# A change to a kernel

A Trainium2 kernel in Tile for eight cores. Each change is traced through the code before it is run; then its result is given, and at the end why.

## The inputs

From the reference program:

~~~python
D_MODEL = 1024
BATCH = 1
SEQ = 512
DEPTH = 2
HEAD_DIM = 64
ROPE_THETA = 10000.0
NORM_EPS = 1e-6
PLE_DIM = 256
BLOCK = 128
A_HEADS = 8
IDX_HEADS = 8
IDX_DIM = 64
TOPK_MAX = 256
B_HEADS = 8
B_KV_HEADS = 2
B_WINDOW = 128
C_HEADS = 8
C_PATTERNS = ((128, 1), (512, 4), (2048, 16))
D_HEADS = 4
D_QK_DIM = 64
D_V_DIM = 128
A_WIDTH = A_HEADS * HEAD_DIM
B_WIDTH = B_HEADS * HEAD_DIM
C_WIDTH = C_HEADS * HEAD_DIM
D_WIDTH = D_HEADS * D_V_DIM
EVEN_SPLITS = (A_WIDTH, HEAD_DIM, HEAD_DIM, IDX_HEADS * IDX_DIM, IDX_DIM, IDX_HEADS, A_WIDTH,
               B_WIDTH, B_KV_HEADS * HEAD_DIM, B_KV_HEADS * HEAD_DIM, B_WIDTH)
ODD_SPLITS = (C_WIDTH, C_WIDTH, C_WIDTH, C_WIDTH,
              D_HEADS * 2 * D_QK_DIM, D_HEADS * 2 * D_QK_DIM, D_WIDTH, D_WIDTH)
kernel_name = 'hybrid_dsa_swa_dilated_diff_trunk'
~~~

The reference program's inputs, by name, type and shape, before any split over the cores:

~~~text
x: bfloat16 [1, 512, 1024]
p: bfloat16 [2, 1, 512, 256]
norm_gain: bfloat16 [2, 1024]
w_in_even: bfloat16 [1, 1024, 3016]
w_out_even: bfloat16 [1, 1024, 1024]
a_q_gain: bfloat16 [1, 64]
a_k_gain: bfloat16 [1, 64]
idx_k_gain: bfloat16 [1, 64]
b_q_gain: bfloat16 [1, 64]
b_k_gain: bfloat16 [1, 64]
b_sinks: bfloat16 [1, 8]
w_in_odd: bfloat16 [1, 1024, 4096]
w_out_odd: bfloat16 [1, 1024, 1024]
c_q_gain: bfloat16 [1, 64]
c_k_gain: bfloat16 [1, 64]
d_q_gain: bfloat16 [1, 64]
d_k_gain: bfloat16 [1, 64]
d_lambda_q1: bfloat16 [1, 64]
d_lambda_k1: bfloat16 [1, 64]
d_lambda_q2: bfloat16 [1, 64]
d_lambda_k2: bfloat16 [1, 64]
d_subln_gain: bfloat16 [1, 128]
ple_norm_gain: bfloat16 [2, 1024]
w_ple_gate: bfloat16 [2, 1024, 1024]
w_ple_proj: bfloat16 [2, 256, 1024]
~~~

## The kernel

This version passes the check below. Parts that the changes do not touch are left out, as marked.

~~~python
import math
import numpy as np
import concourse.bass as bass
from concourse import mybir
NCORE = 8
SEQ = 512
TOK = 64
EPS = 1e-6
NEG = -1e30
NIT = 9
WARM_TOPK = 2
WIQ_A = 4
WARM_POST = (16, 9)
LAMBDA_INIT = 0.8 - 0.6 * math.exp(-0.3)
AX = ("core_a", "core_b", "hbm")
def input_shard_spec():
    return {"x": (None, AX, None), "p": (None, None, AX, None)}
def _rope_tables():
    half = 32
    inv = 10000.0 ** (-np.arange(half, dtype=np.float64) / half)
    ang = np.arange(SEQ, dtype=np.float64)[:, None] * inv[None]
    c, s = np.cos(ang), np.sin(ang)
    return (
        np.concatenate([c, c], 1).astype(np.float32),
        np.concatenate([-s, s], 1).astype(np.float32),
    )
def _core_tables():
    cos, sin = _rope_tables()
    small = np.zeros((NCORE, 128, 133 + NIT), np.float32)
    big = np.zeros((NCORE, 128, 512 + 192), np.float32)
    keys = np.arange(SEQ)
    for r in range(NCORE):
        tok = r * TOK + np.arange(128) % TOK
        small[r, :, 0:64] = cos[tok]
        small[r, :, 64:128] = sin[tok]
        small[r, :, 128] = 1.0 - (r % 2)
        small[r, :, 129] = r % 2
        small[r, :, 130] = 1 + np.arange(128) // 64
        small[r, :, 131] = 3 + np.arange(128) // 64
        small[r, :, 133:] = 2.0 / 5.0 ** (1 + np.arange(NIT))
        big[r, :, 0:512] = np.where(keys[None] <= tok[:, None], 0.0, NEG)
        kpos = r * TOK - 128 + np.arange(192)
        d = tok[:, None] - kpos[None]
        ok = (d >= 0) & (d < 128) & (kpos[None] >= 0)
        big[r, :, 512:704] = np.where(ok, 0.0, NEG)
    return small, big
def _shared_tables():
    cos, sin = _rope_tables()
    bias = np.zeros((128, 1024), np.float32)
    q = np.arange(128)
    for pos in range(4):
        diff = 3 - pos
        d = diff * 128 + q[:, None] - q[None, :]
        cnt = (
            ((d >= 0) & (d <= 128)).astype(int)
            + ((d >= 0) & (d % 4 == 0)).astype(int)
            + ((d >= 0) & (d % 16 == 0)).astype(int)
        )
        bias[:, pos * 128 : (pos + 1) * 128] = np.where(
            cnt > 0, 8.0 * np.log(np.maximum(cnt, 1)), NEG
        )
        bias[:, 512 + pos * 128 : 512 + (pos + 1) * 128] = np.where(d >= 0, 0.0, NEG)
    rope = np.zeros((128, 2, 4, 64), np.float32)
    for t in range(4):
        rope[:, 0, t] = cos[t * 128 : (t + 1) * 128]
        rope[:, 1, t] = sin[t * 128 : (t + 1) * 128]
    return bias, rope.reshape(128, 512)
def kernel(tc, ins, outs):
    nc = tc.nc
    F32, BF, H = mybir.dt.float32, mybir.dt.bfloat16, mybir.dt.float16
    ACT = mybir.ActivationFunctionType
    OP = mybir.AluOpType
    X = mybir.AxisListType.X
    V, S, G, T = nc.vector, nc.scalar, nc.gpsimd, nc.tensor
    groups = [list(range(NCORE))]
    pid_sp = nc.sync.partition_id()
    pid_v = nc.vector.partition_id()
    small_np, big_np = _core_tables()
    bias_np, rope_np = _shared_tables()
    small_d = nc.inline_tensor(small_np.reshape(NCORE * 128, 133 + NIT), name="c_small")
    big_d = nc.inline_tensor(big_np.reshape(NCORE * 128, 704), name="c_big")
    bias_d = nc.inline_tensor(bias_np, name="c_bias")
    rope_d = nc.inline_tensor(rope_np, name="c_rope")
    fold_np = np.equal.outer(np.arange(128) % 64, np.arange(128) % 64).astype(np.float32)
    ident_np = np.eye(128, dtype=np.float32)
    misc_d = nc.inline_tensor(
        np.concatenate([ident_np, fold_np, np.ones((128, 128), np.float32)], 1), name="c_misc"
    )
    import ml_dtypes
    identb_d = nc.inline_tensor(ident_np.astype(ml_dtypes.bfloat16), name="c_identb")
    from contextlib import ExitStack
    es = ExitStack()
    with es:
        es.enter_context(tc.manual_schedule())
        cp = es.enter_context(tc.sbuf_pool(name="const", bufs=1))
        wp = es.enter_context(tc.sbuf_pool(name="work", bufs=2))
        pz = es.enter_context(tc.psum_pool(name="pz", bufs=2))
        ps = es.enter_context(tc.psum_pool(name="ps", bufs=2))
        pt = es.enter_context(tc.psum_pool(name="pt", bufs=2))
        po = es.enter_context(tc.psum_pool(name="po", bufs=1))
        def ct(shape, dt, name, tag=None):
            return cp.tile(shape, dt, name=name, tag=tag or name)
        banks = [po.tile([128, 2, 256], F32, name=f"bank{i}") for i in range(2)]
        turn = [0]
        def oh(name, shape=(128, 4, 64)):
            i = turn[0] % 4
            turn[0] += 1
            ap = banks[i % 2][0 : shape[0], i // 2, 0 : int(np.prod(shape[1:]))]
            return ap.rearrange("p (a b) -> p a b", b=shape[2]) if len(shape) == 3 else ap
        g6 = ct([128, 11, 64], BF, "g6")
        def gload(eng, lst):
            for i, nm in lst:
                eng.dma_start(out=g6[:, i, :], in_=ins[nm][0].partition_broadcast(128))
        gload(nc.gpsimd, [(1, "a_k_gain"), (2, "idx_k_gain"), (4, "b_k_gain")])
        S.preload_act_table_set("natural_log_exp_and_others")
        xt = ct([64, 1024], BF, "xt")
        xv = ins["x"][0]
        nc.sync.dma_start(out=xt[:], in_=xv)
        identb = ct([128, 128], BF, "identb")
        nc.scalar.dma_start(out=identb[:], in_=identb_d[:])
        wkv = ct([128, 8, 128], BF, "wkv")
        gains = ct([16, 128], BF, "gains")
        gains2 = ct([16, 128], BF, "gains2")
        nc.sync.dma_start(out=gains[:], in_=ins["norm_gain"].rearrange("d (c p) -> (d c) p", p=128))
        we = ins["w_in_even"][0].rearrange("(c p) n -> p c n", p=128)
        nc.scalar.dma_start(out=wkv[:], in_=we[:, :, 512:640])
        def wload(ap, n, name, tag=None):
            t = ct([128, ap.shape[1], n], BF, name, tag)
            nc.sync.dma_start(out=t[:], in_=ap)
            return t
        wik = wload(we[:, :, 1152:1224], 72, "wik")
        w2 = wload(we[:, :, 2248:2504], 256, "w2")
        small = ct([128, 133 + NIT], F32, "small")
        nc.sync.dma_start(out=small[:], in_=small_d[bass.ds(pid_sp * 128, 128), :])
        wiq = ct([128, 8, 512], BF, "wiq")
        for i in range(2):
            nc.sync.dma_start(out=wiq[:, 4 * i : 4 * i + 4], in_=we[:, 4 * i : 4 * i + 4, 640:1152])
        wiqh = [wiq[:, 4 * i : 4 * i + 4] for i in range(2)]
        nc.scalar.dma_start(out=gains2[:], in_=ins["ple_norm_gain"].rearrange("d (c p) -> (d c) p", p=128))
        gload(nc.sync, [(0, "a_q_gain"), (3, "b_q_gain")])
        sink = ct([128, 8], BF, "sink")
        nc.sync.dma_start(out=sink[:], in_=ins["b_sinks"][0].partition_broadcast(128))
        misc = ct([128, 384], F32, "misc")
        nc.sync.dma_start(out=misc[:], in_=misc_d[:])
        wbq = ct([128, 8, 512], BF, "wbq")
        def wbq_load(i):
            nc.sync.dma_start(out=wbq[:, 4 * i : 4 * i + 4], in_=we[:, 4 * i : 4 * i + 4, 1736:2248])
        wbq_load(0)
        big = ct([128, 704], F32, "big")
        lamv = ct([128, 4, 64], BF, "lamv")
        subg = ct([128, 1], BF, "subg")
        pin = ct([64, 2, 256], BF, "pin")
        waq = ct([128, 8, 512], BF, "waq")
        wgt = ct([128, 8, 2, 512], BF, "wgt")
        wgate = [None, None]
        wproj = [None, None]
        wod = ins["w_in_odd"][0].rearrange("(c p) n -> p c n", p=128)
        w5 = ct([128, 8, 512], BF, "w5")
        bias1 = ct([128, 1024], F32, "bias1")
        rope1 = ct([128, 2, 4, 64], F32, "rope1")
        later = {}
        def wg_tile(i):
            wgate[i] = ct([128, 8, 1024], BF, f"wg{i}", ("wg0", "woe")[i])
        def wg_load(i):
            nc.sync.dma_start(out=wgate[i][:], in_=ins["w_ple_gate"][i].rearrange("(c p) n -> p c n", p=128))
        def wp_load(i):
            wproj[i] = wload(ins["w_ple_proj"][i].rearrange("(c p) n -> p c n", p=128), 1024, f"wp{i}", ("wp0", "w2")[i])
        def loads_b():
            wbq_load(1)
            nc.sync.dma_start(out=big[:], in_=big_d[bass.ds(pid_sp * 128, 128), :])
            nc.sync.dma_start(out=waq[:], in_=we[:, :, 0:512])
            nc.sync.dma_start(out=wgt[:, :, 1, :], in_=we[:, :, 2504:3016])
            nc.sync.dma_start(out=wgt[:, :, 0, :], in_=we[:, :, 1224:1736])
            nc.sync.dma_start(out=pin[:], in_=ins["p"].rearrange("d b t n -> t (d b) n"))
            nc.sync.dma_start(out=rope1[:].rearrange("p a t d -> p (a t d)"), in_=rope_d[:])
            gload(nc.sync, [(5, "c_q_gain"), (6, "d_q_gain"), (7, "c_k_gain"), (8, "d_k_gain")])
            later["woe"] = wload(ins["w_out_even"][0].rearrange("(c p) n -> p c n", p=128), 1024, "woe")
            wg_tile(0)
            wg_load(0)
            wp_load(0)
            for i, nm in enumerate(["d_lambda_q1", "d_lambda_k1", "d_lambda_q2", "d_lambda_k2"]):
                nc.sync.dma_start(out=lamv[:, i, :], in_=ins[nm][0].partition_broadcast(128))
            nc.sync.dma_start(out=subg[:], in_=ins["d_subln_gain"][0].unsqueeze(1))
            for i, off in enumerate([0, 2048, 512, 2560]):
                nc.sync.dma_start(out=w5[:, :, i * 64 : i * 64 + 64], in_=wod[:, :, bass.ds(pid_sp * 64 + off, 64)])
            nc.sync.dma_start(
                out=w5[:, :, bass.ds((pid_sp % 2) * 64 + 256, 64)],
                in_=wod[:, :, bass.ds(pid_sp * 64 + 1024, 64)],
            )
            nc.sync.dma_start(out=w5[:, :, 384:512], in_=wod[:, :, bass.ds((pid_sp // 2) * 128 + 3072, 128)])
            nc.sync.dma_start(out=bias1[:], in_=bias_d[:])
        def loads_c():
            later["wcg"] = wload(wod[:, :, 1536:2048], 512, "wcg", "waq")
            later["wdg"] = wload(wod[:, :, 3584:4096], 512, "wdg", "wbq")
        def loads_d():
            wg_load(1)
            wp_load(1)
            later["woo"] = wload(ins["w_out_odd"][0].rearrange("(c p) n -> p c n", p=128), 1024, "woo", "wgt")
        epsc = ct([128, 1], F32, "epsc")
        G.memset(epsc[:], EPS)
        forty = ct([128, 1], F32, "forty")
        G.memset(forty[:], 40.0)
        onesb = ct([128, 128], BF, "onesb")
        G.memset(onesb[:], 1.0)
        zero1 = ct([1, 256], H, "zero1")
# ... lines 206 to 216 left out
        def warm(n, rhs, dst):
            for _ in range(n):
                T.matmul(dst, lhsT=identh[0 : rhs.shape[0], :] if rhs.dtype == H else identb[0 : rhs.shape[0], :], rhs=rhs, start=True, stop=True)
        def rsqrt(out, v, scale=1.0, bias=None, newton=False):
            ln = wp.tile(list(out.shape), F32, name="ln", tag="ln%d" % out.shape[1])
            S.activation(ln[:], v, ACT.Ln, scale=scale, bias=0.0 if bias is None else bias)
            S.activation(out, ln[:], ACT.Exp, scale=-0.5)
            if newton:
                V.scalar_tensor_tensor(ln[:], out, -0.5, out, OP.mult, OP.mult)
                V.tensor_tensor(ln[:], ln[:], v, OP.mult)
                V.scalar_tensor_tensor(out, ln[:], 1.5, out, OP.add, OP.mult)
        def bc(ap, n):
            return ap.unsqueeze(1).to_broadcast([ap.shape[0], n, ap.shape[1]])
        ptx = pt.tile([128, 8, 64], BF, name="ptx", tag="pt")
        for c in range(8):
            T.transpose(ptx[:, c, :], xt[:, c * 128 : (c + 1) * 128], identb[0:64, 0:64])
        ptg = pt.tile([128, 16], BF, name="ptg", tag="pt")
        T.transpose(ptg[:], gains[:], identb[0:16, 0:16])
        scr = ps.tile([128, 512], F32, name="scr", tag="s")
# ... lines 236 to 240 left out
        xg = wp.tile([128, 8, 64], F32, name="xg", tag="f512", bufs=1)
# ... lines 242 to 246 left out
        sqx = wp.tile([128, 8, 64], BF, name="sqx", tag="P")
# ... lines 248 to 268 left out
        def proj(out_fn, rhs_fn):
            for c in range(8):
                for i in range(2):
                    for hf in range(2):
                        T.matmul(
                            out_fn(hf),
                            lhsT=hl[i][:, c, :],
                            rhs=rhs_fn(hf, c),
                            start=(c == 0 and i == 0),
                            stop=(c == 7 and i == 1),
                        )
        def qpart(z, w, c0, c1):
            for c in range(c0, c1):
                for i in range(2):
                    for hf in range(2):
                        T.matmul(
                            z[hf * 64 : hf * 64 + 64, 0:256],
                            lhsT=hl[i][:, c, :],
                            rhs=(w[c // 4][:, c % 4, :] if isinstance(w, list) else w[:, c, :]).rearrange("p (j e d) -> p e j d", e=2, d=64)[:, hf],
                            start=(c == 0 and i == 0),
                            stop=(c == 7 and i == 1),
                        )
        def heads(z):
            return z[:, 0:256].rearrange("p (s d) -> p s d", d=64)
        def rope_to(E, t1, z, cg, sg, nh):
            t2 = wp.tile([128, nh, 64], F32, name="t2", tag="t2")
            E.tensor_tensor(t1, z, cg, OP.mult)
            E.tensor_tensor(t2[:, :, 0:32], z[:, :, 32:64], sg[:, :, 0:32], OP.mult)
            E.tensor_tensor(t2[:, :, 32:64], z[:, :, 0:32], sg[:, :, 32:64], OP.mult)
            E.tensor_tensor(t1, t1, t2[:], OP.add)
        def qtrans(q, name):
            qT = ct([128, 2, 4, 128], H, name + "T")
            for f in range(2):
                tp = pt.tile([128, 4, 128], H, name="tpq", tag="pt")
                for j in range(4):
                    T.transpose(tp[:, j, :], q[:, j, f * 64 : f * 64 + 128], identh[:])
                (S.copy if f else V.tensor_copy)(qT[:, f], tp[:])
            return qT
        zk = pz.tile([128, 512], F32, name="zk", tag="z")
# ... lines 308 to 313 left out
        zv = pz.tile([128, 512], F32, name="zv", tag="z")
# ... lines 315 to 318 left out
        sqk = wp.tile([128, 2, 64], F32, name="sqk", tag="sq")
        S.activation(sqk[:], zk3, ACT.Square)
        t1k = wp.tile([128, 2, 64], F32, name="t1k", tag="t1")
        iw = ct([128, 4], F32, "iw")
        V.tensor_copy(iw[:], zk[:, 128:132])
        t2k = wp.tile([128, 2, 64], F32, name="t2k", tag="t2")
        V.tensor_tensor(t1k[:], zk3, tk[0][:], OP.mult)
        ssk = wp.tile([128, 2], F32, name="ssk", tag="ssk", bufs=1)
        V.tensor_reduce(ssk[:], sqk[:], X, OP.add)
        V.tensor_scalar(ssk[:], ssk[:], 1.0 / 64, ep[:], OP.mult, OP.add)
        rsk = wp.tile([128, 2], F32, name="rsk", tag="rsk", bufs=1)
        lnk = wp.tile([128, 2], F32, name="lnk", tag="lnk", bufs=1)
# ... lines 331 to 338 left out
        kq = wp.tile([128, 2, 128], H, name="kq", tag="kq", bufs=1)
# ... lines 340 to 345 left out
        ziqt = pz.tile([128, 512], F32, name="ziq", tag="z")
        qpart(ziqt, wiqh, 0, WIQ_A)
        ptk = pt.tile([128, 2, 128], H, name="ptk", tag="pt")
# ... lines 349 to 355 left out
        kdst = kTa[:, 2:10].rearrange("p r a t -> p r (a t)")
        with tc.collective(replica_groups=groups, shared_outs=[va[:], vb[:, 2:10], kdst], sems=3) as cc:
            r1, r2, r3 = cc.sems
            cc.remote_dma_broadcast_einops(kdst, kTo[:], remote_sem=r3, repeat="R p f -> S p R f")
            cc.remote_dma_broadcast_einops(va[:], vo[:, 0:64], remote_sem=r1, repeat="R (j i) f -> S (R i) j f", sizes={"j": 4, "i": 16})
            cc.remote_dma_broadcast_einops(vb[:, 2:10], vo[:, 64:192], remote_sem=r2, repeat="R p f -> S p R f")
            G.tensor_copy(wbq[0:1, 4, 0:1], kTo[0:1, 0:1])
            cc.wait_inc(r3, 16, acquire=[kdst])
            cc.wait_inc(r1, 16, acquire=[va[:]])
            cc.wait_inc(r2, 16, acquire=[vb[:, 2:10]])
        loads_b()
        t1i = wp.tile([128, 4, 64], F32, name="t1i", tag="t1")
        rope_to(V, t1i[:], ziq, bc(cosr, 4), bc(sinr, 4), 4)
        iqh = wp.tile([128, 4, 192], H, name="iqh", tag="qhl")
# ... lines 370 to 372 left out
        zbqt = pz.tile([128, 512], F32, name="zbq", tag="z")
# ... lines 374 to 377 left out
        def q_pre(z, name):
            zs_ = ct([128, 4, 64], F32, "zsb" + name)
            S.copy(zs_[:], z)
            sq = wp.tile([128, 4, 64], F32, name="sq" + name, tag="sq")
            S.activation(sq[:], z, ACT.Square)
            return zs_, sq
        def q_stat(sq, name):
            ss = wp.tile([128, 4], F32, name="ss", tag="ss")
            V.tensor_reduce(ss[:], sq[:], X, OP.add)
            rs = ct([128, 4], F32, "rs" + name)
            rsqrt(rs[:], ss[:], scale=1.0 / 64, bias=ep[:])
            return rs
        def q_tab(gi, name):
            tb = ct([128, 64], F32, name + "c"), ct([128, 64], F32, name + "s")
            G.tensor_tensor(tb[0][:], cosr, g6[:, gi, :], OP.mult)
            G.tensor_tensor(tb[1][:, 0:32], sinr[:, 0:32], g6[:, gi, 32:64], OP.mult)
            G.tensor_tensor(tb[1][:, 32:64], sinr[:, 32:64], g6[:, gi, 0:32], OP.mult)
            return tb
        def q_rope(zs_, tb, rs):
            t1 = wp.tile([128, 4, 64], F32, name="t1q", tag="t1")
            rope_to(G, t1[:], zs_[:], bc(tb[0][:], 4), bc(tb[1][:], 4), 4)
            G.tensor_tensor(t1[:], t1[:], rs[:].unsqueeze(2).to_broadcast([128, 4, 64]), OP.mult)
            return t1
        def q_hl(t1, name):
            q = wp.tile([128, 4, 192], H, name=name + "h", tag="qhl")
            S.copy(q[:, :, 0:64], t1[:])
            (G.tensor_copy if name == "aq" else S.copy)(q[:, :, 128:192], q[:, :, 0:64] if name == "aq" else t1[:])
            G.tensor_tensor(q[:, :, 64:128], t1[:], q[:, :, 0:64], OP.subtract)
            return q
# ... lines 407 to 421 left out
        def ix_scores(j):
            sc = ps.tile([128, 512], F32, name="sc", tag="s")
            for f in range(2):
                T.matmul(sc[:], lhsT=iqT[:, f, j, :], rhs=ikA, start=(f == 0), stop=(f == 1))
            rls[j] = sc
        def ix_acc(j):
            rl = wp.tile([128, 512], F32, name="rl", tag="sm")
            S.activation(rl[:], rls[j][:], ACT.Relu)
            if j == 0:
                V.tensor_scalar(acc[:], rl[:], iw[:, 0:1], None, OP.mult)
            else:
                V.scalar_tensor_tensor(acc[:], rl[:], iw[:, j : j + 1], acc[:], OP.mult, OP.add)
# ... lines 434 to 448 left out
        ptg2 = pt.tile([128, 16], BF, name="ptg2", tag="pt")
# ... lines 450 to 453 left out
        scf = ps.tile([128, 512], F32, name="scf", tag="s")
# ... lines 455 to 457 left out
        ssb = wp.tile([128, 4], F32, name="ssb", tag="ss")
# ... lines 459 to 461 left out
        t1b = wp.tile([128, 4, 64], F32, name="t1q", tag="t1")
# ... lines 463 to 471 left out
        md = wp.tile([128, 3], F32, name="md", tag="md")
# ... lines 473 to 475 left out
        def sigmoid(out, z, scale=1.0, E=V):
            E.tensor_scalar(z, z, -40.0 / scale, None, OP.max)
            S.activation(out, z, ACT.Exp, scale=-scale)
            S.activation(out, out, ACT.Ln, bias=1.0)
            S.activation(out, out, ACT.Exp, scale=-1.0)
        def gate_mm(w, rhs):
            zg = oh("zg")
            for j in range(4):
                for c in range(8):
                    T.matmul(zg[:, j, :], lhsT=w[:, c, j * 128 : (j + 1) * 128], rhs=rhs[:, c, :], start=(c == 0), stop=(c == 7))
            return zg
        def silu_relu(z, name, tag=None):
            sg = ct([128, 4, 64], F32, name, tag)
            S.activation(sg[:], z, ACT.Relu, bias=forty[:])
            return sg
        def silu_step(sg, k):
            S.activation(sg[:], sg[:], (ACT.Exp, ACT.Ln, ACT.Exp)[k], scale=(-1.0, 1.0, -1.0)[k], bias=(forty[:], 1.0, 0.0)[k])
        def silu_gate(z, name, tag=None):
            sg = silu_relu(z, name, tag)
            for k in range(3):
                silu_step(sg, k)
            return sg
        def softmax_rows(sp, bias, n, init, perm=None, tg=""):
            sm = wp.tile([128, n], F32, name="sm", tag="sm" + tg)
            nm = wp.tile([128, 1], F32, name="nm", tag="nm" + tg)
            V.tensor_tensor_reduce(sm[:], sp, bias, -0.125, init, OP.add, OP.min, nm[:])
            P = wp.tile([128, n], H, name="P", tag="P" + tg)
            den = wp.tile([128, 1], F32, name="den", tag="den" + tg, bufs=2 if tg else 4)
            return (sm, nm, P, den, perm)
        def softmax_exp(st):
            sm, nm, P, den, perm = st
            S.activation(P[:] if perm is None else P[:].rearrange(perm[1], **perm[2]), sm[:] if perm is None else sm[:].rearrange(perm[0], **perm[2]), ACT.Exp, scale=-1.0, bias=nm[:], accum_out=den[:])
        def scale_rows(P, den):
            ri = wp.tile([128, 1], F32, name="ri", tag="ri")
            V.reciprocal(ri[:], den[:])
            V.tensor_scalar(P[:], P[:], ri[:], None, OP.mult)
        yT = ct([128, 8, 64], H, "yT")
        pT = ct([128, 4, 64], BF, "pT")
        def proj_p(i):
            pp = pz.tile([128, 8, 64], F32, name="pp", tag="z")
            for n in range(8):
                for kc in range(2):
                    T.matmul(pp[:, n, :], lhsT=wproj[i][:, kc, n * 128 : (n + 1) * 128], rhs=pT[:, i * 2 + kc, :], start=(kc == 0), stop=(kc == 1))
            return pp
        st = {}
        def b_scores(j):
            sc = ps.tile([128, 512], F32, name="scb", tag="s")
            for f in range(2):
                T.matmul(sc[:, 0:192], lhsT=st["bqT"][:, f, j, :], rhs=st["kw"][:, :, j // 2, :], start=(f == 0), stop=(f == 1))
            st["sc", j] = sc
        def b_max(j):
            st["sm", j] = softmax_rows(st["sc", j][:, 0:192], big[:, 512:704], 192, sinkf[:, j : j + 1])
        def b_exp(j):
            softmax_exp(st["sm", j])
            st["es", j] = wp.tile([128, 1], F32, name="es_", tag="es_", bufs=4)
            S.activation(st["es", j][:], sinkf[:, j : j + 1], ACT.Exp, scale=-1.0, bias=st["sm", j][1][:])
        def b_scale(j):
            den = st["sm", j][3]
            V.tensor_tensor(den[:], den[:], st["es", j][:], OP.add)
            scale_rows(st["sm", j][2], den)
        def b_den(j):
            den = st["sm", j][3]
            V.tensor_tensor(den[:], den[:], st["es", j][:], OP.add)
        def b_rec(j):
            st["ri", j] = wp.tile([128, 1], F32, name="rib", tag="rib")
            V.reciprocal(st["ri", j][:], st["sm", j][3][:])
        def b_mul(j):
            P = st["sm", j][2]
            G.tensor_scalar(P[:], P[:], st["ri", j][:], None, OP.mult)
        def b_tr(j):
            tp = pt.tile([64, 3, 128], H, name="tpb", tag="pt")
            for s in range(3):
                T.transpose(tp[:, s, :], st["sm", j][2][:, s * 64 : s * 64 + 64], identh[:])
            st["tp", j] = tp
        def b_cp(j):
            st["PT", j] = wp.tile([64, 3, 128], H, name="PTb", tag="PTb")
            S.copy(st["PT", j][:], st["tp", j][:])
        def b_pv(j):
            for hf in range(2):
                for s in range(3):
                    T.matmul(
                        st["oB"][hf * 64 : hf * 64 + 64, j, :],
                        lhsT=st["vw"][:, s, (j // 2) * 64 : (j // 2) * 64 + 64],
                        rhs=st["PT", j][:, s, hf * 64 : hf * 64 + 64],
                        start=(s == 0),
                        stop=(s == 2),
                    )
        def aq_part(c0):
            if c0 == 0:
                st["zaq"] = pz.tile([128, 512], F32, name="zaq", tag="z")
            qpart(st["zaq"], waq, c0, c0 + 2)
        def qtr_mm(q, name):
            st[name] = ct([128, 2, 4, 128], H, name)
            for f in range(2):
                tp = pt.tile([128, 4, 128], H, name="tpq", tag="pt")
                for j in range(4):
                    T.transpose(tp[:, j, :], q[:, j, f * 64 : f * 64 + 128], identh[:])
                st[name, f] = tp
        def qtr_cp(name):
            V.tensor_copy(st[name][:, 0], st[name, 0][:])
            S.copy(st[name][:, 1], st[name, 1][:])
        t1c = ct([128, 4, 4, 64], F32, "t1c")
        t1s = ct([128, 4, 4, 64], F32, "t1s")
        def tables1(kd):
            gg = g6[:, 5 + kd, :]
            G.tensor_tensor(t1c[:, :, kd, :], rope1[:, 0], bc(gg, 4), OP.mult)
            G.tensor_tensor(t1s[:, :, kd, 0:32], rope1[:, 1, :, 0:32], bc(gg[:, 32:64], 4), OP.mult)
            G.tensor_tensor(t1s[:, :, kd, 32:64], rope1[:, 1, :, 32:64], bc(gg[:, 0:32], 4), OP.mult)
        def slot(k):
# ... lines 585 to 603 left out
            elif k == 3:
# ... lines 605 to 607 left out
                ptp = pt.tile([128, 4, 64], BF, name="ptp", tag="pt")
# ... lines 609 to 612 left out
            elif k == 4:
                st["zsa"], st["sqa"] = q_pre(heads(st["zaq"]), "a")
                st["t1a"] = wp.tile([128, 4, 64], F32, name="t1q", tag="t1")
# ... lines 616 to 618 left out
            elif k == 5:
                b_exp(0)
                st["ssa"] = wp.tile([128, 4], F32, name="ssa", tag="ss")
# ... lines 622 to 651 left out
        fst = pz.tile([128, 512], F32, name="fst", tag="z")
        for k in range(NIT):
            if k == 6:
                wsc2 = pz.tile([128, 512], F32, name="wsc2", tag="z")
            cd = wp.tile([128, 1], F32, name="cd", tag="cd")
            ca = wp.tile([128, 1], F32, name="ca", tag="ca")
            u0 = wp.tile([128, 1], BF, name="u0", tag="u0")
            u1 = wp.tile([128, 1], BF, name="u1", tag="u1")
# ... lines 660 to 666 left out
            bs = wp.tile([128, 3], F32, name="bs", tag="bs")
# ... lines 668 to 671 left out
            md = wp.tile([128, 3], F32, name="md", tag="md")
# ... lines 673 to 704 left out
        def a_scores(j):
            sc = ps.tile([128, 512], F32, name="sca", tag="s")
            for f in range(2):
                T.matmul(sc[:], lhsT=aqT[:, f, j, :], rhs=akA, start=(f == 0), stop=(f == 1))
            return sc
        def a_tr(P):
            tp = pt.tile([128, 4, 128], H, name="tpa", tag="pt")
            for s in range(4):
                T.transpose(tp[:, s, :], P[:, s * 128 : s * 128 + 128], identh[:])
            return tp
        def a_cp(j, tp):
            PT = wp.tile([128, 4, 128], H, name="PT", tag="PT")
            (V.tensor_copy if j >= 2 else S.copy)(PT[:], tp[:])
            return PT
        def a_pv(j, PT):
            for hf in range(2):
                for s in range(4):
                    T.matmul(
                        oA[hf * 64 : hf * 64 + 64, j, :],
                        lhsT=va[:, s, :],
                        rhs=PT[:, s, hf * 64 : hf * 64 + 64],
                        start=(s == 0),
                        stop=(s == 3),
                    )
        def a_max(sc):
            return softmax_rows(sc[:], abias[:], 512, 3e38, perm=perm, tg="A")
        def wm(n):
            warm(n, wiqh[0][:, 0, 0:512], wsc2[:])
# ... lines 733 to 790 left out
        HALF = (slice(0, 4), slice(4, 8))
        def colsum(sqs, fill=None):
            pss = ps.tile([128, 64], F32, name="pss", tag="s")
            for c in range(8):
                if c == 4 and fill is not None:
                    wf = pz.tile([128, 512], F32, name="wf", tag="z")
                    warm(4, fill, wf[:])
                T.matmul(pss[:], lhsT=onesb[:], rhs=sqs[c // 4][:, c % 4, :], start=(c == 0), stop=(c == 7))
            return pss
        def mm4(w, rhs, h, o, k0):
            if k0 == 0:
                T.matmul(o[:], lhsT=zero1[0:1, 0:128], rhs=zero1[0:1, :], start=True, stop=False)
            for n in range(4):
                for kc in range(k0, k0 + 4):
                    nn = h * 4 + n
                    T.matmul(o[:, n, :], lhsT=w[:, kc, nn * 128 : (nn + 1) * 128], rhs=rhs[:, kc, :], start=False, stop=(kc == 7 and n == 3))
        def square_half(src, name):
            sq = wp.tile([128, 4, 64], BF, name=name, tag="sqh")
            S.activation(sq[:], src, ACT.Square)
            return sq
        def post(i, xin, yt, wo, name, x2, pp):
# ... lines 812 to 822 left out
                    gT[:, 2 + i, HALF[h]].unsqueeze(2).to_broadcast([128, 4, 64]), OP.mult, OP.mult,
                )
            zgs = [oh(name + "z") for h in range(2)]
            mm4(wgate[i], hg, 0, zgs[0], 0)
            pss = colsum(sqs)
            r = ct([128, 64], F32, name + "r")
            rsqrt(r[:], pss[:], scale=1.0 / 1024, bias=epsc[:])
            mm4(wgate[i], hg, 0, zgs[0], 4)
            mm4(wgate[i], hg, 1, zgs[1], 0)
            mm4(wgate[i], hg, 1, zgs[1], 4)
            wps = pz.tile([128, 512], F32, name="wps", tag="z")
            warm(WARM_POST[i], wo[:, 0, 0:512], wps[:])
            zr = [None, None]
            th = [None, None]
            for h in range(2):
                zr[h] = wp.tile([128, 4, 64], F32, name="zr", tag="zz")
                V.tensor_tensor(zr[h][:], zgs[h][:], bc(r[:], 4), OP.mult)
                V.tensor_scalar(zr[h][:], zr[h][:], -40.0 / 32, None, OP.max)
                th[h] = wp.tile([128, 4, 64], F32, name="thp", tag="zc")
            for h, i_ in ((0, 0), (0, 1), (1, 0), (0, 2), (1, 1), (1, 2)):
                S.activation(th[h][:], (zr if i_ == 0 else th)[h][:], (ACT.Exp, ACT.Ln, ACT.Exp)[i_], scale=(-32.0, 1.0, -1.0)[i_], bias=(0.0, 1.0, 0.0)[i_])
            V.tensor_tensor(th[0][:], th[0][:], pp[:, HALF[0], :], OP.mult)
            V.tensor_tensor(x2[:, HALF[0], :], th[0][:], x1[:, HALF[0], :], OP.add)
            V.tensor_tensor(th[1][:], th[1][:], pp[:, HALF[1], :], OP.mult)
            yield 0
            V.tensor_tensor(x2[:, HALF[1], :], th[1][:], x1[:, HALF[1], :], OP.add)
            yield 1
        x2 = ct([128, 8, 64], F32, "x2")
        h1 = ct([128, 8, 64], H, "h1")
        sq2 = []
        for h in post(0, xT[:], yT, later["woe"], "l0", x2[:], pp0):
            V.tensor_tensor(h1[:, HALF[h], :], x2[:, HALF[h], :], gT[:, 1, HALF[h]].unsqueeze(2).to_broadcast([128, 4, 64]), OP.mult)
            sq2.append(square_half(x2[:, HALF[h], :], "sq2"))
        pss1 = colsum(sq2)
        v1 = ct([128, 64], F32, "v1")
        V.tensor_scalar(v1[:], pss1[:], 1.0 / 1024, EPS, OP.mult, OP.add)
        vhl = ct([16, 2, 64], BF, "vhl")
        V.tensor_copy(vhl[:, 0], v1[0:16, :])
        V.tensor_tensor(vhl[:, 1], v1[0:16, :], vhl[:, 0], OP.subtract)
        hA = ct([128, 8, 512], H, "hA", "wiq")
        vrow = ct([16, 2, 8, 64], BF, "vrow")
        hd = [hA[:, HALF[h], :].rearrange("p c (r t) -> p c r t", r=8) for h in range(2)]
        with tc.collective(replica_groups=groups, shared_outs=[hd[0], hd[1], vrow[:]], sems=3) as cc:
            s1_, s2_, s3_ = cc.sems
            for h, sm_ in ((0, s1_), (1, s2_)):
                cc.remote_dma_broadcast_einops(hd[h], h1[:, HALF[h], :], remote_sem=sm_, repeat="R p c t -> S p c R t")
            cc.remote_dma_broadcast_einops(vrow[:], vhl[:], remote_sem=s3_, repeat="R p a t -> S p a R t")
            wg_tile(1)
            G.tensor_copy(wgate[1][0:1, 0, 0:1], v1[0:1, 0:1])
            cc.wait_inc(s1_, 16, acquire=[hd[0]])
            cc.wait_inc(s2_, 16, acquire=[hd[1]])
            cc.wait_inc(s3_, 16, acquire=[vrow[:]])
        loads_d()
        r1 = ct([128, 64], F32, "r1")
        rsqrt(r1[:], v1[:])
        r14 = r1[:].unsqueeze(1).to_broadcast([128, 4, 64])
        zgc = gate_mm(later["wcg"], h1)
        zgd = gate_mm(later["wdg"], h1)
        zzc = ct([128, 4, 64], F32, "zzc", "gzb")
        zzd = ct([128, 4, 64], F32, "zzd", "gza")
        V.tensor_tensor(zzc[:], zgc[:], r14, OP.mult)
        V.tensor_tensor(zzd[:], zgd[:], r14, OP.mult)
        sgc = silu_gate(zzc[:], "sgc", "sgb")
        sgd = silu_gate(zzd[:], "sgd", "sga")
        lj = wp.tile([128, 64], F32, name="lj", tag="lj", bufs=1)
        ls = ct([128, 2], F32, "ls")
        for i in range(2):
            V.tensor_tensor_reduce(lj[:], lamv[:, 2 * i, :], lamv[:, 2 * i + 1, :], 1.0, 0.0, OP.mult, OP.add, ls[:, i : i + 1])
        le = ct([128, 2], F32, "le")
        S.activation(le[:], ls[:], ACT.Exp)
        nlam = ct([128, 1], F32, "nlam")
        V.scalar_tensor_tensor(nlam[:], le[:, 1:2], -LAMBDA_INIT, le[:, 0:1], OP.add, OP.subtract)
        sub1 = ct([128, 1], F32, "sub1")
        V.tensor_scalar(sub1[:], subg[:], 1.0 - LAMBDA_INIT, None, OP.mult)
        z1 = {}
        def zmm(t):
            z1[t] = pz.tile([128, 512], F32, name="z1", tag="z") if t < 2 else ps.tile([128, 512], F32, name="z1b", tag="s")
            for c in range(8):
                T.matmul(z1[t][:], lhsT=hA[:, c, t * 128 : t * 128 + 128], rhs=w5[:, c, :], start=(c == 0), stop=(c == 7))
        zmm(0)
        pv1 = ps.tile([128, 4], F32, name="pv1", tag="s")
        for t in range(4):
            for i in range(2):
                T.matmul(pv1[:, t : t + 1], lhsT=vrow[0:1, i, 2 * t : 2 * t + 2, :].rearrange("p r t -> p (r t)"), rhs=onesb[0:1, 0:1], start=(i == 0), stop=(i == 1))
        vcol = ct([128, 4], F32, "vcol")
        V.tensor_copy(vcol[:], pv1[:])
        ep1 = ct([128, 4], F32, "ep1")
        V.tensor_scalar(ep1[:], vcol[:], EPS, None, OP.mult)
        rcol = ct([128, 4], F32, "rcol")
        rsqrt(rcol[:], vcol[:])
        qT1 = ct([128, 4, 128], H, "qT1", "zsbb")
        kT1 = ct([128, 4, 128], H, "kT1", "zsba")
        vcd = ct([128, 4, 256], H, "vcd", "aqT")
        a2 = ct([128, 8, 2, 64], H, "a2", "iqT")
        nst = {}
        def n_front(t):
            zq = z1[t][:, 0:256].rearrange("p (s d) -> p s d", d=64)
            sq = wp.tile([128, 4, 64], F32, name="sq1", tag="sq")
            S.activation(sq[:], zq, ACT.Square)
            t1 = wp.tile([128, 4, 64], F32, name="t1", tag="t1")
            t2 = wp.tile([128, 4, 64], F32, name="t2", tag="t2")
            V.tensor_tensor(t1[:], zq, t1c[:, t], OP.mult)
            ss = wp.tile([128, 4], F32, name="ss", tag="ss")
            V.tensor_reduce(ss[:], sq[:], X, OP.add)
            V.tensor_tensor(t2[:, :, 0:32], zq[:, :, 32:64], t1s[:, t, :, 0:32], OP.mult)
            V.tensor_tensor(t2[:, :, 32:64], zq[:, :, 0:32], t1s[:, t, :, 32:64], OP.mult)
            rs = wp.tile([128, 4], F32, name="rs", tag="rs")
            rsqrt(rs[:], ss[:], scale=1.0 / 64, bias=ep1[:, t : t + 1])
            (V if t == 3 else G).tensor_tensor(t1[:], t1[:], t2[:], OP.add)
            S.activation(vcd[:, t, :], z1[t][:, 256:512], ACT.Copy, scale=rcol[:, t : t + 1])
            nst[t] = (t1, rs)
        def n_qk(t):
            t1, rs = nst[t]
            qk = wp.tile([128, 4, 64], H, name="qk", tag="qk")
            V.tensor_tensor(qk[:], t1[:], rs[:].unsqueeze(2).to_broadcast([128, 4, 64]), OP.mult)
            nst["qk", t] = qk
        def n_tr(t):
            qk = nst["qk", t]
            tp = pt.tile([128, 2, 128], H, name="tp1", tag="pt")
            for s in range(2):
                T.transpose(tp[:, s, :], qk[:, 2 * s : 2 * s + 2, :].rearrange("p a d -> p (a d)"), identh[:])
            nst["tp", t] = tp
        def n_cp(t):
            tp = nst["tp", t]
            V.tensor_copy(qT1[:, t, :], tp[:, 0, :])
            S.copy(kT1[:, t, :], tp[:, 1, :])
        ast = {}
        def at_scores(t, hd_):
            n = (t + 1) * 128
            sc = ps.tile([128, 512], F32, name="sc1", tag="s")
            T.matmul(
                sc[:, 0:n],
                lhsT=qT1[hd_ * 64 : hd_ * 64 + 64, t, :],
                rhs=kT1[hd_ * 64 : hd_ * 64 + 64, 0 : t + 1, :],
                start=True,
                stop=True,
            )
            ast["sc", t, hd_] = sc
        def at_soft(t, hd_):
            n = (t + 1) * 128
            b0 = hd_ * 512 + 512 - n
            ast["sm", t, hd_] = softmax_rows(ast["sc", t, hd_][:, 0:n], bias1[:, b0 : b0 + n], n, 3e38, tg="A")
            softmax_exp(ast["sm", t, hd_])
        def at_scale(t, hd_):
            sm_ = ast["sm", t, hd_]
            scale_rows(sm_[2], sm_[3])
            tp = pt.tile([128, 4, 128], H, name="tpp", tag="pt")
            for s in range(t + 1):
                T.transpose(tp[:, s, :], sm_[2][:, s * 128 : (s + 1) * 128], identh[:])
            ast["tp", t, hd_] = tp
        def at_cp(t, hd_, on_v):
            PT = wp.tile([128, 4, 128], H, name="PT1", tag="PT")
            (V.tensor_copy if on_v else S.copy)(PT[:, 0 : t + 1, :], ast["tp", t, hd_][:, 0 : t + 1, :])
            o = oh("o1", (128, 128))
            for s in range(t + 1):
                T.matmul(o[:], lhsT=vcd[:, s, hd_ * 128 : hd_ * 128 + 128], rhs=PT[:, s, :], start=(s == 0), stop=(s == t))
            ast["o", t, hd_] = o
        def at_out(t, hd_, on_v):
            (V.tensor_copy if on_v else S.copy)(a2[:, 2 * t : 2 * t + 2, hd_, :], ast["o", t, hd_][:].rearrange("p (r t) -> p r t", t=64))
        items = [(t, h) for t in range(4) for h in range(2)]
        def step(i, soft=True):
            if i < 8 and soft:
                at_soft(*items[i])
            if i + 2 < 8:
                at_scores(*items[i + 2])
            if 1 <= i <= 8:
                at_scale(*items[i - 1])
            if 2 <= i <= 9:
                at_cp(*items[i - 2], i == 9)
                warm(1, later["wcg"][:, 0, :], wpb[:])
            if i == 9:
                V.tensor_tensor(sgc[:], sgc[:], zzc[:], OP.mult)
            if i >= 3:
                at_out(*items[i - 3], i % 2 == 0)
        zmm(1)
        n_front(0)
        zmm(2)
        n_front(1)
        n_qk(0)
        zmm(3)
        n_tr(0)
        n_front(2)
        n_qk(1)
        n_tr(1)
        wpb = pz.tile([128, 512], F32, name="wpb", tag="z")
        warm(6, later["wcg"][:, 0, :], wpb[:])
        n_front(3)
        n_cp(0)
        at_scores(0, 0)
        n_cp(1)
        n_qk(2)
        n_tr(2)
        at_scores(0, 1)
        at_soft(0, 0)
        n_qk(3)
        n_tr(3)
        n_cp(2)
        at_scores(1, 0)
        n_cp(3)
        step(1)
        for i in range(2, 11):
            step(i)
        V.tensor_tensor(sgd[:], sgd[:], zzd[:], OP.mult)
        a2r = ct([128, 8, 2, 64], H, "a2r", "bqT")
        a2i = a2[:].rearrange("p s a t -> p s (a t)")
        a2o = a2r[:].rearrange("p s a t -> p s (a t)")
        with tc.collective(replica_groups=groups, shared_outs=[a2o], sems=1) as cc:
            (recv,) = cc.sems
            cc.remote_dma_broadcast_einops(a2o, a2i, remote_sem=recv, rearrange="R p S f -> S p R f")
            cc.wait_inc(recv, 16, acquire=[a2o])
        pp1 = proj_p(1)
        wpa = pz.tile([128, 512], F32, name="wpa", tag="z")
        warm(10, later["wcg"][:, 0, :], wpa[:])
        y1 = ct([128, 8, 64], H, "y1", "yT")
        rc = a2r[:].rearrange("p (j e) a t -> p e a j t", e=2)
        od = wp.tile([128, 4, 64], F32, name="od", tag="t1")
        V.scalar_tensor_tensor(od[:], rc[:, 1, 1], nlam[:], rc[:, 0, 1], OP.mult, OP.add)
        sqd = wp.tile([128, 4, 64], BF, name="sqd", tag="sqh")
        S.activation(sqd[:], od[:], ACT.Square)
        pd = ps.tile([128, 256], F32, name="pd", tag="s")
        T.matmul(pd[:], lhsT=onesb[:], rhs=sqd[:].rearrange("p h t -> p (h t)"), start=True, stop=True)
        oc = wp.tile([128, 4, 64], F32, name="oc", tag="t2")
        V.tensor_tensor(oc[:], rc[:, 0, 0], rc[:, 1, 0], OP.add)
        V.tensor_tensor(y1[:, 0:4, :], oc[:], sgc[:], OP.mult)
        V.tensor_tensor(od[:], od[:], sgd[:], OP.mult)
        rd = wp.tile([128, 256], F32, name="rd", tag="sq")
        rsqrt(rd[:], pd[:], scale=1.0 / 128, bias=epsc[:])
        V.scalar_tensor_tensor(y1[:, 4:8, :], od[:], sub1[:], rd[:].rearrange("p (h t) -> p h t", t=64), OP.mult, OP.mult)
        x4 = ct([128, 8, 64], BF, "x4", "h1")
        of = [ct([64, 512], BF, f"of{h}") for h in range(2)]
        for h in post(1, x2[:], y1, later["woo"], "l1", x4[:], pp1):
            pf = pt.tile([64, 512], BF, name="pf", tag="pt")
            for c in range(4):
                T.transpose(pf[:, c * 128 : (c + 1) * 128], x4[:, h * 4 + c, :], identb[:])
            (V.tensor_copy if h else S.copy)(of[h][:], pf[:])
        fint = ct([64, 2, 8, 512], BF, "fin", "wg0")
        fin = [fint[:, h] for h in range(2)]
        with tc.collective(replica_groups=groups, shared_outs=[fin[0], fin[1]], sems=2) as cc:
            f1, f2 = cc.sems
            cc.remote_dma_broadcast_einops(fin[0], of[0][:], remote_sem=f1, repeat="R p f -> S p R f")
            cc.remote_dma_broadcast_einops(fin[1], of[1][:], remote_sem=f2, repeat="R p f -> S p R f")
            cc.wait_inc(f1, 16, acquire=[fin[0]])
            cc.wait_inc(f2, 16, acquire=[fin[1]])
        for h in range(2):
            nc.sync.dma_start(out=outs[0][0][:, h * 512 : (h + 1) * 512].rearrange("(r p) n -> p r n", p=64), in_=fin[h])
~~~

## The check

Each version is built for the chip and then run in the instruction-level simulator with its race detector on. The run must end, and the outputs must be finite and agree with the reference within bounds. A version can fail by a data race, a semaphore race, a deadlock, NaN or inf, wrong values, a read of memory that it has not written, or a refusal by the build. The simulator fills memory that was never written with NaN and refuses most reads of bytes that still belong to an earlier tile. Tile gives a tile its slot at its first write; tiles of one tag take their slots in the order in which the code first writes them, while other ready work may be reordered; a deadlock over slots is found when the kernel is built.

## Change 1, to the kernel above

~~~diff
--- before.py
+++ after.py
@@ -2,6 +2,7 @@
 import numpy as np
 import concourse.bass as bass
 from concourse import mybir
+from concourse.libnrt import PhysicalAddress, get_dma_mask_from_physical, logical_to_physical_core_id
 NCORE = 8
 SEQ = 512
 TOK = 64
@@ -1059,9 +1060,19 @@
         fin = [fint[:, h] for h in range(2)]
         with tc.collective(replica_groups=groups, shared_outs=[fin[0], fin[1]], sems=2) as cc:
             f1, f2 = cc.sems
-            cc.remote_dma_broadcast_einops(fin[0], of[0][:], remote_sem=f1, repeat="R p f -> S p R f")
-            cc.remote_dma_broadcast_einops(fin[1], of[1][:], remote_sem=f2, repeat="R p f -> S p R f")
-            cc.wait_inc(f1, 16, acquire=[fin[0]])
-            cc.wait_inc(f2, 16, acquire=[fin[1]])
+            cc.wait_entry_barrier(synchronizes=[])
+            for arm in tc.SwitchCoreId([mybir.EngineType.Pool], n=128):
+                rank = arm.logical % NCORE
+                chip = [logical_to_physical_core_id(arm.logical - rank + q, arm.pa.node_id) % 128 for q in range(NCORE)]
+                root = PhysicalAddress.from_phys(chip[0], node_id=arm.pa.node_id)
+                for h, sm_ in ((0, f1), (1, f2)):
+                    cc.remote_dma(
+                        fint[:, h, rank], of[h][:], remote_sem=sm_, pid=root.pnc, routing_id=root.rid,
+                        dma_engine_mask=get_dma_mask_from_physical(int(arm) % 128, chip[0]),
+                    )
+                if rank == 0:
+                    inc = sum(bin(get_dma_mask_from_physical(c, chip[0])).count("1") for c in chip)
+                    cc.wait_inc(f1, inc, acquire=[fin[0]])
+                    cc.wait_inc(f2, inc, acquire=[fin[1]])
         for h in range(2):
             nc.sync.dma_start(out=outs[0][0][:, h * 512 : (h + 1) * 512].rearrange("(r p) n -> p r n", p=64), in_=fin[h])
~~~

### Trace

1. The diff, hunk by hunk.
   - Hunk 1 imports `PhysicalAddress`, `get_dma_mask_from_physical` and `logical_to_physical_core_id`.
   - Hunk 2 removes two `remote_dma_broadcast_einops` calls (`of[h]` into `fin[h]` on all cores) and two unconditional `wait_inc(..., 16, ...)`.
   - Hunk 2 adds an entry barrier and a `tc.SwitchCoreId` over Pool with `n=128`. Each arm has two `cc.remote_dma` calls into `fint[:, h, rank]`, addressed to `root`. Under `if rank == 0` it has two waits for a computed `inc`.
   - Buffers touched: `of0` and `of1` ([64,512] BF), and `fint` ([64,2,8,512] BF, tag `wg0`). Semaphores: `f1`, `f2`. No PSUM bank or new pool tag. The closing loop of two sync DMAs into `outs[0][0]` is unchanged.

2. Names. Is each new name defined before use? `fint`, `of`, `cc`, `f1`, `f2` and `NCORE` exist above. `arm.logical`, `arm.pa.node_id` and `int(arm)` belong to the switch object, whose code is not shown. `mybir` is imported. Inside the loop `h` is rebound, as the closing loop also does. `fin` keeps its two views. Nothing unbound is visible.

3. Shapes and destination indices. `fint[:, h, rank]` takes 64 partitions, one half and one slot, which leaves [64,512]. `of[h][:]` is [64,512] BF. First trip, rank 0, h=0: bytes 0 to 1023 of each partition. Middle trip, rank 4, h=0: bytes 4096 to 5119. Last trip, rank 7, h=1: (8+7)*1024 = 15360 to 16383. The tile is 2*8*512*2 = 16384 bytes per partition, so the last write ends exactly at its end. The tag `wg0` was sized by `[128, 8, 1024]` BF, also 16384 bytes. The 16 destinations are disjoint. The output rearrange `(r p) n -> p r n` with p=64 reads slot r as tokens 64r to 64r+63, matching core r's tokens. On the root the placement is right.

4. Addresses. With `rank = arm.logical % 8`, does every member of a group pick the same root? `arm.logical - rank` is the group's first logical core, and `chip[q]` maps that base plus q. For logical 5, rank is 5 and the base is 0. For logical 13, rank is 5 and the base is 8. All eight arms of a group give the same `chip[0]`. One root per group follows.

5. Semaphore counts. Each sender uses `get_dma_mask_from_physical(own, chip[0])`, and `inc` sums the set bits of that mask over all eight senders. If each sender posts one increment per participating engine, `f1` reaches `inc` only when all eight senders' engines have finished, and `f2` likewise. The old constant 16 counted eight senders in the broadcast form, which would be two per sender. The new form computes its total rather than assuming two, so the disagreement is not a fault. The Trainium skill's DMA page says that two in-flight transfers sharing a semaphore can satisfy a partial count early. Here only the complete total is awaited, and `f1` and `f2` are separate. The count for `remote_dma` itself rests on unseen builder code.

6. Can a core hang? Ranks 1 to 7 have no wait on `f1` or `f2`, and nothing sends to their copies of those semaphores. Rank 0 waits for all eight, its own send included. Every core reaches `wait_entry_barrier`, which stands before the switch and outside any arm. No circular wait appears in the printed lines.

7. Could a send reach the root while `wg0` is still in use there? The old tenant is `wgate[0]`, read by `mm4(wgate[i], ...)` in the first `post`, long before. `fint` is in `shared_outs` and the entry barrier precedes every send. The root's output DMA also follows its acquiring waits. On the root, the write and read order is covered.

8. Source order. `of[0]` is filled by `S.copy` and `of[1]` by `V.tensor_copy`, both traced before the collective. The Pool sends read those tiles as operands, and Tile generates the waits for such dependences. No later write to `of` follows. Closed for the source.

9. What do ranks 1 to 7 hold in `fin` when the unchanged last loop runs? The loop is
   `nc.sync.dma_start(out=outs[0][0][...], in_=fin[h])`
   and it has no rank condition. In the earlier version the repeat `R p f -> S p R f` wrote all eight slots on every core, and every core then waited. In the new version every `remote_dma` carries `pid=root.pnc`, so all 16 writes of a group land in core 0's SBUF.

10. Following rank 1. Its arm issues two sends to the root, skips the `if rank == 0` body and leaves the switch. Its own `fint` has received 0 of 16 slots. The `wg0` slot last received `wg_load(0)`, the layer-0 gate weights. Then sync reads all 64 partitions by 8192 bytes for h=0 and again for h=1. Those bytes belong to the earlier tile `wg0`; no transfer wrote them as `fint`. Rank 7 is identical. Only rank 0 reads valid data.

11. Does any line give those cores valid data or stop their read? `wait_inc` writes nothing and is not in their arms. No memset of `fint` exists, and no local copy of `of` into a non-root `fint` exists either: core r's own slot goes to the root too. The `shared_outs` declaration may tell the scheduler that `fint` is produced, but no bytes arrive. If the simulator counts the slot as handed over by that declaration, the values read are stale, finite gate weights, and those cores' outputs would be wrong. If it keeps the earlier owner, the read is refused. Whether the check compares only core 0's output is not printed. That alone would not lift the ban on the stale read.

12. Neighbours. On Pool the preceding work of the second `post` is partly left out and is not guessed at. The sync queue's last DMAs on non-root cores have no remote arrival to wait for, so they may run early, which does not alter step 10.

13. Weighing. Root addressing, slot indices, counts and barrier trace cleanly on the printed lines. The fault is certain in dataflow: seven of eight cores read a `fint` that nobody wrote on them, in memory last filled with the layer-0 gate weights. The forecast is a refused read of another tile's bytes at the final output DMA on a non-root core. Wrong values come second, if ownership is considered transferred. A pass stays possible only if the non-root read is tolerated and only the root's output is compared.

Verdict before the run: it reads memory that it has not written, or goes out of bounds (chance of passing: 27 in 100).

### Result

The version read memory that it had not written, or went out of bounds.

~~~text
concourse.bass_interp.WorkerFailure: Worker process crashed during simulation: 2 (exit code 1), 8 (exit code 1)
Worker 2 raised RuntimeError: Attempt to read data for sbuf tensor fin_2072 (id: 367) accessed memory that's potentially conflicting with
- wg0_441 (line 103, id: 60)
(The other workers' errors are in this exception's `raised`, and on stderr.)
~~~

## Trying a fix

Steps 9 and 10 found this fault: `fin_2072` is `fint`, `wg0_441` is the gate weights' tile, and the unconditional final loop reads it. The printed worker 2 and the listed worker 8 are likely non-root. The output DMAs need the `rank == 0` condition too.

~~~diff
--- before.py
+++ after.py
@@ -1075,4 +1075,4 @@
                     cc.wait_inc(f1, inc, acquire=[fin[0]])
                     cc.wait_inc(f2, inc, acquire=[fin[1]])
-        for h in range(2):
-            nc.sync.dma_start(out=outs[0][0][:, h * 512 : (h + 1) * 512].rearrange("(r p) n -> p r n", p=64), in_=fin[h])
+                    for h in range(2):
+                        nc.gpsimd.dma_start(out=outs[0][0][:, h * 512 : (h + 1) * 512].rearrange("(r p) n -> p r n", p=64), in_=fin[h])
~~~

Only the root's arm now reads `fint`, and each read waits for that arm's count on `f1` or `f2`. The DMAs move to Pool because the switch covers Pool alone; Pool issues both sends first, so its waits cannot hold its own data back. The other cores leave their output unwritten, which fails if the check compares it. A computed `inc` that differs from the real increments would also show now. Chance of passing: 69 in 100.

The patched version passed the check.

The run bears out the cause and shows that this check accepts a non-root output that no line writes. It does not show that any of those cores' outputs are right, and the patched version was not run on a chip. The patch cures the fault and keeps the gather to one root. It gives up the sync queue for the two output DMAs. A second switch over the sync engine after the collective, untested, could keep it.

## Why change 1 failed

The stated check decides the case: most reads of bytes that still belong to an earlier tile are refused, and the output DMA's read of `fin[h]` is one of them. Before the change, the removed `repeat="R p f -> S p R f"` broadcasts filled every core's copy of `fint`, and each core's closing reads waited for those counts. That made the unconditional loop safe.

On a chip, by the code, the non-root cores of the failing version would store stale gate weights as their output (not run); whether that harms depends on whether those outputs are used, which is not printed.

The trace in hindsight. The forecast was right. Step 10 decided it.

Step 6's "Rank 0 waits for all eight" treats `wait_inc` as holding the core; its sentence on `wait_entry_barrier` stands. By default `wait_inc` executes nothing; later accesses of `fin[0]` and `fin[1]` wait. Its "Ranks 1 to 7 have no wait" holds only inside their arms. In the failing version the closing reads stand after the join, so on every core they wait for the largest count over the arms, and the join itself adds what an arm did not announce. On the non-root cores that wait is met without any data arriving, and step 12's "may run early" holds only once the join has added its counts. The no-cycle finding survives.

Step 5 left `remote_dma`'s count to unseen builder code; that the patched version passes with the same sends and `inc` settles it for the simulator. The first run settles step 11's doubt: declaring `shared_outs` does not hand over the old tile's bytes.

To carry over. When a broadcast to all cores becomes a send to one root, check every later unconditional read of the destination on the other cores. Ask who writes those bytes there, and which earlier tile of the same tag held the slot.
